# A change to a kernel

A Trainium2 kernel in raw Bass. Each change is traced through the code before it is run; then its result is given, and at the end why.

## The inputs

From the reference program:

~~~python
D_MODEL = 1024
BATCH = 1
SEQ = 1024
DEPTH = 1
DEC_BATCH = 8
DEC_SEQ = 1
PAST_LEN = 1024
PAGE_SIZE = 128
HEAD_DIM = 64
H_FOX = 6
H_SB = 6
FOX_W = H_FOX * HEAD_DIM
SB_W = H_SB * HEAD_DIM
D_LRU = D_MODEL - FOX_W - SB_W
LRU_BLOCKS = 4
LRU_BW = D_LRU // LRU_BLOCKS
LRU_C = 8.0
LRU_CONV = 4
D_FF = 2816
FFN_CONV = 3
Q_BLOCK = 128
DN_ALPHA = (2 * DEPTH) ** 0.25
DN_BETA = (8 * DEPTH) ** -0.25
LN_EPS = 1e-5
FGATE_BIAS = 3.0
IN_SIZES = (FOX_W, FOX_W, FOX_W, H_FOX, SB_W, SB_W, SB_W, D_LRU, D_LRU)
IN_SCALES = (1.0, 1.0, DN_BETA, 1.0, 1.0, 1.0, DN_BETA, 1.0, 1.0)
IN_SPLITS = tuple(int(v) for v in np.cumsum(IN_SIZES)[:-1])
kernel_name = "hybrid_fox_sb_rglru_step"
~~~

The reference program's inputs, by name, type and shape:

~~~text
x_prompt: float32 [1, 1024, 1024]
x_sample: float32 [8, 1, 1024]
cache_fox_k: float32 [1, 80, 128, 6, 64]
cache_fox_v: float32 [1, 80, 128, 6, 64]
cache_fox_logf: float32 [1, 80, 128, 6]
cache_sb_k: float32 [1, 80, 128, 6, 64]
cache_sb_v: float32 [1, 80, 128, 6, 64]
state_lru_h: float32 [1, 8, 256]
state_lru_conv: float32 [1, 8, 3, 256]
state_ffn_conv: float32 [1, 8, 2, 2816]
page_table: int32 [8, 8]
c_prompt: float32 [1, 1024]
c_sample: float32 [8, 1024]
w_ada: float32 [1, 1024, 6144]
b_ada: float32 [1, 6144]
w_in: float32 [1, 1024, 2822]
b_fgate: float32 [1, 6]
w_lru_conv: float32 [1, 4, 256]
b_lru_conv: float32 [1, 256]
w_rgate: float32 [1, 4, 64, 64]
b_rgate: float32 [1, 256]
w_igate: float32 [1, 4, 64, 64]
b_igate: float32 [1, 256]
lru_lambda: float32 [1, 256]
w_out: float32 [1, 1024, 1024]
ln1_g: float32 [1, 1024]
ln1_b: float32 [1, 1024]
w_up: float32 [1, 1024, 5632]
w_ffn_conv: float32 [1, 3, 2816]
b_ffn_conv: float32 [1, 2816]
w_down: float32 [1, 2816, 1024]
ln2_g: float32 [1, 1024]
ln2_b: float32 [1, 1024]
~~~

## The kernel

This version passes the check below. Parts that the changes do not touch are left out, as marked.

~~~python
import concourse.bass as bass
from concourse import mybir
from concourse.alu_op_type import AluOpType as ALU
from contextlib import ExitStack
F32 = mybir.dt.float32
F32R = mybir.dt.float32r
I32 = mybir.dt.int32
ACT = mybir.ActivationFunctionType
AX = mybir.AxisListType
ds = bass.ds
P = 128
def hybrid_step(nc, i, o):
    SEQ, D = i["x_prompt"].shape[1:]
    NB = i["x_sample"].shape[0]
    TOK = SEQ + NB
    NCH = 3
    CH = TOK // NCH
    KT = D // P
    TT = SEQ // P
    HD = i["cache_fox_k"].shape[4]
    H = i["cache_fox_k"].shape[3]
    W = H * HD
    WT = W // P
    DL = i["state_lru_h"].shape[2]
    LT = DL // P
    DFF = i["w_down"].shape[1]
    FT = DFF // P
    NPG = i["page_table"].shape[1]
    NPOOL = i["cache_fox_k"].shape[1]
    NC = NB + 1
    FQ, FK, FV, FG = 0, W, 2 * W, 3 * W
    SQ = FG + H
    SK, SV, XR = SQ + W, SQ + 2 * W, SQ + 3 * W
    XG = XR + DL
# ... lines 35 to 37 left out
    with ExitStack() as ctx:
        def sb(name, shape, dt=F32):
            return ctx.enter_context(nc.sbuf_tensor(name, shape, dt))
        def sem(name):
            return ctx.enter_context(nc.semaphore(name))
        def sems(name, n):
            return [sem(f"{name}{k}") for k in range(n)]
        qk_scr = nc.dram_tensor("qk_scr", [2, 2 * W, SEQ], F32).ap()
        f_scr = nc.dram_tensor("f_scr", [4, H, SEQ], F32).ap()
        sq_scr = nc.dram_tensor("sq_scr", [NB, 2 * W], F32).ap()
        psA = ctx.enter_context(nc.psum_tensor("psA", [P, 3, 512], F32))
        psB = ctx.enter_context(nc.psum_tensor("psB", [P, 3, 512], F32))
        psT = ctx.enter_context(nc.psum_tensor("psT", [P, 2, 512], F32))
# ... lines 51 to 55 left out
        NVA = 6 * KT + 4 * LT + 4 * LT + 2 * KT
        NVB = 4 * FT
        NVC = NB * 3 * LT + NB * LT
        NVD = NB * 2 * FT
        vecT = sb("vecT", [P, NVA + NVB + NVC + NVD])
        cT = sb("cT", [P, KT, NC])
        w_raw = sb("w_raw", [P, 4, KT, P])
        w_hi = sb("w_hi", [P, 2, KT, P], F32R)
        w_lo = sb("w_lo", [P, 2, KT, P], F32R)
# ... lines 65 to 70 left out
        def sbA(name, shape, dt=F32):
            return stA.enter_context(nc.sbuf_tensor(name, shape, dt))
# ... lines 73 to 85 left out
        A_ADA = 0
        A_WLC = 6 * KT
        A_BLC = A_WLC + 4 * LT
        A_BR = A_BLC + LT
        A_BI = A_BR + LT
        A_LAM = A_BI + LT
        A_L1G = A_LAM + LT
        A_L1B = A_L1G + KT
        A_WFC = NVA
        A_BFC = NVA + 3 * FT
        A_SLC = NVA + NVB
        A_SLH = A_SLC + NB * 3 * LT
        A_SFC = NVA + NVB + NVC
        st = ExitStack()
        def sb1(name, shape, dt=F32):
            return st.enter_context(nc.sbuf_tensor(name, shape, dt))
# ... lines 102 to 111 left out
        def sb2(name, shape, dt=F32):
            return st2.enter_context(nc.sbuf_tensor(name, shape, dt))
# ... lines 114 to 118 left out
        def sb3(name, shape, dt=F32):
            return st3.enter_context(nc.sbuf_tensor(name, shape, dt))
# ... lines 121 to 128 left out
        def sb4(name, shape, dt=F32):
            return st4.enter_context(nc.sbuf_tensor(name, shape, dt))
# ... lines 131 to 136 left out
        def sb5(name, shape, dt=F32):
            return st5.enter_context(nc.sbuf_tensor(name, shape, dt))
# ... lines 139 to 148 left out
        def sb6(name, shape, dt=F32):
            return st6.enter_context(nc.sbuf_tensor(name, shape, dt))
# ... lines 151 to 159 left out
        def sb7(name, shape, dt=F32):
            return st7.enter_context(nc.sbuf_tensor(name, shape, dt))
# ... lines 162 to 194 left out
        def sb8(name, shape, dt=F32):
            return st8.enter_context(nc.sbuf_tensor(name, shape, dt))
# ... lines 197 to 203 left out
        GMAX = 6
        GROUPS = []
# ... lines 206 to 209 left out
        def sb9(name, shape, dt=F32):
            return st9.enter_context(nc.sbuf_tensor(name, shape, dt))
# ... lines 212 to 220 left out
        def sbB(name, shape, dt=F32):
            return stB.enter_context(nc.sbuf_tensor(name, shape, dt))
# ... lines 223 to 268 left out
        s_lr = sem("s_lr")
# ... lines 270 to 276 left out
        g_wl = sems("g_wl", 2)
        g_wh = sem("g_wh")
        g_ws = sem("g_ws")
        g_pm = sem("g_pm")
# ... lines 281 to 321 left out
        s_b = sem("s_b")
# ... lines 323 to 351 left out
        F_STEPS = 2 * TT
        F_USES = [(s, b) for s in range(F_STEPS) for b in range(1 if s % TT < 4 else 2)]
        F_N = len(F_USES)
        def f_cum(s):
            return sum(1 for x, _ in F_USES if x <= s)
        B_ONE = [(c, kb, max(0, kb * P - 512 * c)) for c in range(2) for kb in range(4 * c + 3, -1, -1)]
        B_STEPS = [(par,) + x for x in B_ONE for par in range(2)]
        B_N = len(B_STEPS)
        B_LAST = [max(k for k, x in enumerate(B_STEPS) if x[0] == g % 2 and x[1] == g // 2) for g in range(4)]
        assert B_N % 4 == 0 and TT == 8
        SCALE = HD ** -0.5
        BIG = 40.0
        LN_EXP = "natural_log_exp_and_others"
        R_CONV = 7 * LT + 1
        R_LOGA = R_CONV + 4 + LT
        R_ONE = R_LOGA + 3
        R_COLS = R_ONE + 2 + LT + 2 + 1
        R_ROWS = R_COLS + 4
        D_SELF, D_MAX, D_MIN = 4, 8, 10
        D_FOX, D_SB, D_P = D_MIN + 3, D_MIN + 6, D_MIN + 7
        D_ACC = D_P + 1
        D_LAST = D_ACC + 4
        def y_bank(tt):
            return (psT[:, 0:2], psB[:, 1:3])[tt % 2]
        V_BANKS = [psA[:, 0], psA[:, 1], psA[:, 2], psB[:, 0], psB[:, 1], psB[:, 2], psT[:, 0], psT[:, 1]]
        def z_bank(k):
            return (psA[:, 0], psB[:, 0], psT[:, 0])[k % 3]
        block = ctx.enter_context(nc.Block())
        FG_N = 6 * WT
        ADA1 = 2 * KT * P // 512
        ADA2 = 4 * KT * P // 512
        ADA_IN = ADA2 - 2 * WT
        NSMALL = 16
        pools = (i["cache_fox_k"][0].rearrange("n t h d -> n t (h d)"),
                 i["cache_sb_k"][0].rearrange("n t h d -> n t (h d)"))
        ALPHA = 2.0 ** 0.25
        EPS = 1e-5
        NF = [sum(GROUPS[:k]) for k in range(len(GROUPS) + 1)]
        G_UP0 = [KT + 2 * NF[k] + KT * k for k in range(len(GROUPS))]
        G_DN0 = [KT + 2 * NF[k + 1] + KT * k for k in range(len(GROUPS))]
        w_out = i["w_out"][0].rearrange("(k p) n -> p k n", p=P)
# ... lines 393 to 399 left out
        def v_pages(engine, b, kind):
            for p in range(NPG):
                page = engine.value_load(table[0:1, ds(b * NPG + p, 1)], min_val=0, max_val=NPOOL - 1)
                engine.wait_ge(d_v, 2 * NPG * b + NPG * kind + p + 1)
                engine.dma_start(v_page[:, kind, p], vpools[kind][ds(page, 1)].rearrange("a t w -> (a t) w")).then_inc(s_vl[NPG * kind + p], 16)
        @block.sync
        def _(sp):
            small = 0
            def load(dst, src):
                nonlocal small
                small += 16
                sp.dma_start(dst, src).then_inc(s_small, 16)
            sp.dma_start(c_rows[0:1], i["c_prompt"]).then_inc(s_c, 16)
            sp.dma_start(c_rows[1:NC], i["c_sample"]).then_inc(s_c, 16)
# ... lines 414 to 435 left out
            for h in range(2):
                sp.dma_start(x_rows[:, h * TT // 2:(h + 1) * TT // 2], xv[:, h * TT // 2:(h + 1) * TT // 2]).then_inc(s_x[h], 16)
            def ada_load(n, slot):
                sp.wait_ge(s_amm, n - 1)
                sp.dma_start(w_ada1[:, slot], w_ada[:, :, ds(n * 512, 512)]).then_inc(s_al[slot], 16)
            def w_load(n, slot, col):
                sp.wait_ge(s_wlo, n + 1)
                sp.dma_start(w_raw[:, slot], w_in[:, :, ds(col, P)]).then_inc(s_wl[slot], 16)
            for n in range(2, ADA1):
                ada_load(n, n % 2)
# ... lines 446 to 449 left out
            def pages(u, b, kind):
                sp.wait_ge(s_km, 8 * u + 8)
                sp.dma_start(q_row[:, kind], sq_scr[ds(b, 1), kind * W:kind * W + W].to_broadcast([P, W])).then_inc(s_ql[kind], 16)
                for p in range(NPG):
                    page = sp.value_load(table[0:1, ds(b * NPG + p, 1)], min_val=0, max_val=NPOOL - 1)
                    sp.wait_ge(s_kfree, 8 * u + p + 1)
                    if kind == 0:
                        sp.dma_start(lf_pages[:, p, ds(b, 1), :].rearrange("p a h -> p (a h)"),
                                     i["cache_fox_logf"][0][ds(page, 1)].rearrange("a t h -> (a t) h")).then_inc(s_lf, 16)
                    sp.dma_start(k_page[:, p], pools[kind][ds(page, 1)].rearrange("a t w -> (a t) w")).then_inc(s_kl[p], 16)
            def q_tile(t, columns):
                for j in range(2):
                    w_load(2 * t + j + 2, j, columns[j])
                    ada_load(ADA1 + ADA_IN + 2 * t + j, j)
# ... lines 464 to 468 left out
            def kv_tile(t, columns):
                for j in range(4):
                    if columns[j] is None:
                        sp.wait_ge(s_wlo, FG_N + 1)
                        sp.dma_start(w_raw[:, 0, :, 0:H], w_in[:, :, FG:FG + H]).then_inc(s_wl[0], 16)
                    else:
                        w_load(2 * WT + 4 * t + j + 2, j % 2, columns[j])
                    if j == 0:
                        sp.wait_ge(s_sq, 16)
                    pages(4 * t + j, 2 * t + j // 2, j % 2)
# ... lines 479 to 494 left out
            def qkv_load(fox, t, par):
                hd = 2 * t + par
                row = hd * HD + (0 if fox else W)
                for half in range(2):
                    sp.dma_start(q_raw[half * HD:half * HD + HD, par], qk_scr[0, ds(row, HD)]).then_inc(s_hl[par], 16)
                    sp.dma_start(k_raw[half * HD:half * HD + HD, par], qk_scr[1, ds(row, HD)]).then_inc(s_hl[par], 16)
                v = o["p_fox_v" if fox else "p_sb_v"][0, 0].rearrange("(t p) h d -> p t h d", p=P)
                sp.dma_start(v_raw[:, par], v[:, :, ds(hd, 1)].rearrange("p t a d -> p t (a d)")).then_inc(s_hl[par], 16)
            def f_load(t, par):
                hd = 2 * t + par
                sp.dma_start(fq_rows[0:2, par].bitcast(F32), f_scr[0:2, ds(hd, 1)].rearrange("n a s -> n (a s)")).then_inc(s_fl[par], 16)
                sp.dma_start(fk_rows[2:4, par].bitcast(F32), f_scr[2:4, ds(hd, 1)].rearrange("n a s -> n (a s)")).then_inc(s_fl[par], 16)
# ... lines 507 to 515 left out
            for par in range(2):
                sp.wait_ge(s_b, par + 3)
                qkv_load(True, 1, par)
            with sp.Fori(1, WT - 1) as t:
                for par in range(2):
                    sp.wait_ge(s_b, 2 * t + par + 3)
                    f_load(t, par)
                    qkv_load(True, t + 1, par)
            for par in range(2):
                sp.wait_ge(s_b, 2 * WT - 2 + par + 3)
                f_load(WT - 1, par)
                qkv_load(False, 0, par)
            with sp.Fori(1, WT) as t:
                for par in range(2):
                    sp.wait_ge(s_b, H + 2 * t + par + 1)
                    qkv_load(False, t, par)
            sp.wait_ge(s_gw0, 1)
            for g, name in enumerate(("w_rgate", "w_igate")):
                bw = i[name].shape[2]
                for n in range(i[name].shape[1]):
                    r = n * bw % P
                    sp.dma_start(gate_w[r:r + bw, g, n * bw // P, r:r + bw], i[name][0, n]).then_inc(s_gw, 16)
            sp.dma_start(o["s_lru_conv"][0, :, 0:2], i["state_lru_conv"][0, :, 1:3]).then_inc(s_cc, 16)
            sp.dma_start(o["s_ffn_conv"][0, :, 0:1], i["state_ffn_conv"][0, :, 1:2]).then_inc(s_cc, 16)
            with sp.Fori(0, NB) as b:
                v_pages(sp, b, 0)
            sp.wait_ge(r_p, 5)
            sp.wait_ge(r_d, R_ROWS)
            sp.dma_start(o["p_lru_conv"][0, 0], lru_rows[0:3]).then_inc(s_lr, 16)
            sp.dma_start(o["p_lru_h"][0], lru_rows[3:4]).then_inc(s_lr, 16)
            sp.dma_start(o["s_lru_h"][0], lru_rows[4:4 + NB]).then_inc(s_lr, 16)
            sp.dma_start(o["s_lru_conv"][0, :, 2], lru_rows[4 + NB:4 + 2 * NB]).then_inc(s_lr, 16)
            def g_load(m, slot, src, nk=KT):
                sp.wait_ge(g_ws, m + 1)
                sp.dma_start(w_raw[:, slot, 0:nk], src).then_inc(g_wl[slot], 16)
            sp.wait_ge(s_b, 2 * H + 2)
            with sp.Fori(0, KT // 2) as t:
                for j in range(2):
                    g_load(2 * t + j, j, w_out[:, :, ds((2 * t + j) * P, P)])
            for j in range(2):
                g_load(KT + j, j, w_up[:, :, j * DFF:j * DFF + P])
            for tt in range(TT):
                if tt == 0:
                    sp.wait_ge(d_v, 2 * NPG * (NB + 1))
                    sp.wait_ge(s_lr, 64)
                    sp.wait_ge(d_d, D_LAST)
                    sp.wait_ge(d_t, 6)
                    sp.wait_ge(r_p, 5)
                if tt >= 2:
# ... lines 565 to 567 left out
            for k, gs in enumerate(GROUPS):
# ... lines 569 to 571 left out
                with sp.Fori(0, KT // 2) as t:
                    for j in range(2):
                        g_load(G_DN0[k] + 2 * t + j, j, w_down[:, NF[k]:NF[k] + gs, ds((2 * t + j) * P, P)], gs)
            sp.wait_ge(g_pm, G_DN0[-1] + KT + 2)
            sp.dma_start(ln2g[:], i["ln2_g"].to_broadcast([P, D])).then_inc(y_b, 16)
            sp.dma_start(ln2b[:], i["ln2_b"].to_broadcast([P, D])).then_inc(y_b, 16)
# ... lines 578 to 588 left out
            sp.wait_ge(y_fs, 32)
            sp.wait_ge(s_lr, 64)
            sp.wait_ge(s_cc, 32)
            sp.wait_ge(s_sq, 16 * 5)
        @block.gpsimd
        def _(pool):
# ... lines 595 to 608 left out
            nc.gpsimd.affine_select(out=tri[:, 1], in_=tri[:, 1], compare_op=ALU.is_ge, fill=0.0, base=-1,
                                    pattern=[[1, P]], channel_multiplier=-1).then_inc(s_const, 1)
            def unit(u, kind, round_):
                for p in range(NPG):
                    if p == 0:
                        pool.wait_ge(s_ql[kind], 16 * round_)
                    pool.wait_ge(s_kl[p], 16 * (u + 1))
                    last = nc.gpsimd.tensor_tensor(k_page[:, p], k_page[:, p], q_row[:, kind], ALU.mult)
                    last.then_inc(s_km, 1)
# ... lines 618 to 631 left out
            with pool.Fori(0, WT) as t:
                for x in range(B_N):
                    par, c, kb, q0 = B_STEPS[x]
                    pool.wait_ge(b_h, B_N * t + x + 1)
                    nc.gpsimd.tensor_tensor(w_lo2[:, x % 2, q0:512], z_w[:, x % 4, q0:512], w_hi2[:, x % 2, q0:512].bitcast(F32),
                                            ALU.subtract).then_inc(b_lo, 1)
            with pool.Fori(0, NB) as b:
                v_pages(pool, b, 1)
            for n in range(2 * KT):
                f, cols = n % KT, slice(n // KT * 512, n // KT * 512 + 512)
                pool.wait_ge(n_hi, n + 1)
                nc.gpsimd.tensor_tensor(acts_lo[:, f, cols], h2_full[:, n % 2], acts_hi[:, f, cols].bitcast(F32), ALU.subtract).then_inc(n_lo, 1)
            pool.wait_ge(y_b, 48)
            for tt in range(TT + 1):
# ... lines 646 to 649 left out
        def _(dve):
# ... lines 651 to 663 left out
            def mod_evict(n, chunk, bank):
                dve.wait_ge(s_atr, n + 1)
                nc.vector.tensor_tensor(modT[:, ds(4 * chunk, 4)], bank.rearrange("p (k c) -> p k c", c=NC),
                                        vecT[:, ds(4 * chunk, 4)].rearrange("p (k c) -> p k c", c=1).to_broadcast([P, 4, NC]),
                                        ALU.add).then_inc(s_aev, 1)
# ... lines 669 to 671 left out
            nc.vector.tensor_scalar(modT[:, KT:2 * KT], modT[:, KT:2 * KT], 1.0, None, ALU.add).then_inc(s_one, 1)
            def split(n, half, round_, cols=P):
                dve.wait_ge(s_wl[half], 16 * round_)
                dve.wait_ge(s_pm, n + 1)
                nc.vector.tensor_copy(w_hi[:, half, :, 0:cols], w_raw[:, half, :, 0:cols]).then_inc(s_whi, 1)
                dve.wait_ge(s_whi, n + 1)
                nc.vector.tensor_tensor(w_lo[:, half, :, 0:cols], w_raw[:, half, :, 0:cols], w_hi[:, half, :, 0:cols].bitcast(F32),
                                        ALU.subtract).then_inc(s_wlo, 1)
            split(0, 0, 1)
            for h in range(2):
                for f in range(KT):
# ... lines 683 to 686 left out
                    nc.vector.tensor_tensor(acts_lo[:, f, h * 512:h * 512 + 512], h_full[:, n % 2],
                                            acts_hi[:, f, h * 512:h * 512 + 512].bitcast(F32), ALU.subtract).then_inc(s_hlo, 1)
            dve.wait_ge(s_vt, 3)
            dve.wait_ge(s_one, 1)
# ... lines 691 to 699 left out
            def reduce(u, kind, b):
                for p in range(NPG):
                    dve.wait_ge(s_km, 8 * u + p + 1 + 2 * NPG)
                    nc.vector.tensor_reduce(scores[:, kind, p, ds(b, 1), :].rearrange("p a h -> p (a h)"),
                                            k_page[:, p].rearrange("p (h d) -> p h d", d=HD),
                                            AX.X, ALU.add).then_inc(s_kfree, 1)
# ... lines 706 to 715 left out
            V = nc.vector
            def step(ins):
                ins.then_inc(s_fc, 1)
            def gates_logit():
                dve.wait_ge(s_const, 2)
                V.tensor_copy(ident_r[:], ident[:])
                V.tensor_copy(mask_r[:], mask_f[:]).then_inc(s_cr, 1)
                dve.wait_ge(s_c, 48)
                dve.wait_ge(s_pe, FG_N + 3)
                step(V.tensor_scalar(fg_y[:], fgT, bfg[:, 0:1], -1.0, ALU.add, ALU.mult))
                dve.wait_ge(s_fc, 1)
                step(V.tensor_scalar(fg_e[:], fg_y[:], BIG, None, ALU.min))
            def gates_log():
                dve.wait_ge(s_fa, 2)
                step(V.tensor_tensor(fg_e[:], fg_e[:], fg_y[:], ALU.max))
                dve.wait_ge(s_fc, 3)
                step(V.tensor_scalar(lgT[:], fg_e[:], -1.0, None, ALU.mult))
            def gates_sum():
                dve.wait_ge(s_fc, 4)
                step(V.tensor_tensor_scan(fcum[:], ones[0:H].to_broadcast([H, SEQ]), lgT[:, 0:SEQ], 0.0, ALU.mult, ALU.add))
                dve.wait_ge(s_fc, 5)
                step(V.tensor_copy(fparts[:, 0], fcum[:]))
                dve.wait_ge(s_fc, 6)
                step(V.tensor_tensor(fparts[:, 1], fcum[:], fparts[:, 0].bitcast(F32), ALU.subtract))
                step(V.tensor_scalar(fparts[:, 2], fparts[:, 0].bitcast(F32), -1.0, None, ALU.mult))
                dve.wait_ge(s_fc, 7)
                step(V.tensor_scalar(fparts[:, 3], fparts[:, 1].bitcast(F32), -1.0, None, ALU.mult))
# ... lines 743 to 761 left out
            def build_qk(m, par):
                dve.wait_ge(s_hl[par], 16 * 5 * (m + 1))
                V.tensor_scalar(q_hi[:, par], q_raw[:, par], SCALE, None, ALU.mult)
                V.tensor_copy(k_st[:, par], k_raw[:, par]).then_inc(s_bh[par], 1)
                dve.wait_ge(s_bh[par], 2 * m + 1)
                V.scalar_tensor_tensor(out=q_lo[:, par], in0=q_raw[:, par], scalar=SCALE, in1=q_hi[:, par].bitcast(F32),
                                       op0=ALU.mult, op1=ALU.subtract)
                V.tensor_tensor(k_st[HD:P, par], k_raw[HD:P, par], k_st[HD:P, par].bitcast(F32), ALU.subtract)
            def build_v(m, par):
                V.tensor_copy(v_st[:, par, :, 0:HD], v_raw[:, par]).then_inc(s_bh[par], 1)
                dve.wait_ge(s_bh[par], 2 * m + 2)
                V.tensor_tensor(v_st[:, par, :, HD:2 * HD], v_raw[:, par], v_st[:, par, :, 0:HD].bitcast(F32), ALU.subtract).then_inc(s_b, 1)
            def build(m, par):
                build_qk(m, par)
                build_v(m, par)
            def out_bank(g, n, par, tile, q0, bank):
                r = slice(par * HD, par * HD + HD)
                dve.wait_ge(o_c, n + 1)
                V.tensor_tensor(o_sum[r], bank[0:HD], o_low[r], ALU.add).then_inc(o_x, 1)
                dve.wait_ge(o_x, n + 1)
                V.tensor_copy(acts_hi[r, ds(tile, 1), q0:q0 + 512].rearrange("p a n -> p (a n)"), o_sum[r]).then_inc(o_h, 1)
                dve.wait_ge(o_h, n + 1)
                V.tensor_tensor(acts_lo[r, ds(tile, 1), q0:q0 + 512].rearrange("p a n -> p (a n)"), o_sum[r],
                                acts_hi[r, ds(tile, 1), q0:q0 + 512].rearrange("p a n -> p (a n)").bitcast(F32), ALU.subtract).then_inc(o_l, 1)
            build(0, 0)
            dve.wait_ge(s_fs, 64)
            dve.wait_ge(s_lo_, 32)
            with dve.Fori(0, WT) as t:
                for s in range(F_STEPS + 5):
# ... lines 791 to 795 left out
                    if 1 <= s < F_STEPS + 1:
# ... lines 797 to 800 left out
                        nk = (x % TT + 1) * P
                        V.tensor_scalar(probs[:, x % 3, 0:nk], probs[:, x % 3, 0:nk], row_inv[:, x:x + 1], None, ALU.mult).then_inc(f_n, 1)
                    if 2 <= s < F_STEPS + 2:
                        x = s - 2
                        for u, (y, b) in enumerate(F_USES):
                            if y == x:
                                nb = min(4, x % TT + 1 - 4 * b)
                                dve.wait_ge(f_h, F_N * t + u + 1)
                                V.tensor_tensor(pt_lo[:, x % 2, 4 * b:4 * b + nb], psT[:, b, 0:nb * P].rearrange("p (k n) -> p k n", n=P),
                                                pt_hi[:, x % 2, 4 * b:4 * b + nb].bitcast(F32), ALU.subtract).then_inc(f_l, 1)
                    if s >= 7 and (s - 4) % 4 == 3:
                        g = (s - 4) // 4
# ... lines 813 to 819 left out
            def stick_breaking(t, last_one):
                for k in range(B_N + 5):
                    if k >= B_N and k < B_N + 2 and not last_one:
                        dve.wait_ge(b_z, B_N * t + B_N)
                        build_qk(WT + t + 1, k - B_N)
                    if k < B_N:
                        par, c, kb, q0 = B_STEPS[k]
                        dve.wait_ge(b_c, B_N * t + k + 1)
                        V.tensor_scalar(z_e[:, k % 3, q0:512], z_s[:, k % 4, q0:512], BIG, None, ALU.min).then_inc(b_m, 1)
                    if 2 <= k < B_N + 2:
                        x = k - 2
                        par, c, kb, q0 = B_STEPS[x]
                        dve.wait_ge(b_k, B_N * t + x + 1)
                        dve.wait_ge(b_lo, B_N * t + max(0, x - 3))
                        V.tensor_tensor(z_w[:, x % 4, q0:512], z_s[:, x % 4, q0:512], proj_ps[par][:, 2, q0:512], ALU.subtract).then_inc(b_t, 1)
                    if 4 <= k < B_N + 4:
                        x = k - 4
                        par, c, kb, q0 = B_STEPS[x]
                        dve.wait_ge(b_w, B_N * t + x + 1)
                        dve.wait_ge(b_o, B_N * t + max(0, x - 1))
                        V.tensor_copy(w_hi2[:, x % 2, q0:512], z_w[:, x % 4, q0:512]).then_inc(b_h, 1)
                    if 1 <= k < B_N + 1:
                        x = k - 1
                        par, c, kb, q0 = B_STEPS[x]
                        dve.wait_ge(b_l, B_N * t + x + 1)
                        V.tensor_tensor(z_sp[:, x % 4, q0:512], z_e[:, x % 3, q0:512], z_s[:, x % 4, q0:512], ALU.max).then_inc(b_s, 1)
                    for g in range(4):
                        if k == min(B_LAST[g] + 5, B_N + 4):
                            out_bank(g, 4 * WT + 4 * t + g, g % 2, WT + t, g // 2 * 512, proj_ps[g % 2][:, 1])
                if not last_one:
                    dve.wait_ge(b_o, B_N * t + B_N)
                    for par in range(2):
                        build_v(WT + t + 1, par)
            build(WT, 1)
            with dve.Fori(0, WT - 1) as t:
                stick_breaking(t, False)
            stick_breaking(WT - 1, True)
            V.memset(gate_w[:], 0.0).then_inc(s_gw0, 1)
            dd = 0
            def dstep(ins):
                nonlocal dd
                dd += 1
                ins.then_inc(d_d, 1)
                dve.wait_ge(d_d, dd)
            dstep(V.tensor_tensor(d_qk[:], smpT[:, 0:2 * WT:2], smpT[:, 2 * WT:6 * WT:4], ALU.mult))
            V.memset(d_hm[:], 0.0).then_inc(d_d, 1)
            dd += 1
            dve.wait_ge(d_d, dd)
            for t in range(WT):
                V.memset(d_hm[0:HD, t, 2 * t:2 * t + 1], 1.0)
# ... lines 870 to 910 left out
            def rstep(ins):
                nonlocal rd
                rd += 1
                ins.then_inc(r_d, 1)
                dve.wait_ge(r_d, rd)
# ... lines 916 to 932 left out
            def v_units(t):
                for i4 in range(NB // 2):
                    for kind in range(2):
                        u = NB * t + 2 * i4 + kind
                        dve.wait_ge(d_v, NPG * (u + 3))
                        dve.wait_ge(d_ac, u + 7)
                        b = NB // 2 * t + i4
                        V.scalar_tensor_tensor(out=d_acc[:, kind], in0=V_BANKS[2 * i4 + kind][0:R48, 0:W], scalar=d_grp[:, b:b + 1],
                                               in1=d_acc[:, kind], op0=ALU.mult, op1=ALU.add).then_inc(d_ac, 1)
# ... lines 942 to 956 left out
                rstep(V.tensor_tensor_scan(r_t[:, t, 0:SEQ], r_a[:, t, 0:SEQ], r_i[:, t, 0:SEQ], 0.0, ALU.mult, ALU.add))
            h0 = vecT[:, A_SLH:A_SLH + NB * LT].rearrange("p (b f) -> p f b", f=LT)
            rstep(V.tensor_tensor(r_t[:, :, SEQ:TOK], r_a[:, :, SEQ:TOK], h0, ALU.mult))
            rstep(V.tensor_tensor(r_t[:, :, SEQ:TOK], r_t[:, :, SEQ:TOK], r_i[:, :, SEQ:TOK], ALU.add))
            V.tensor_copy(lru_cols[:, :, 0:3], xrT[:, :, SEQ - 3:SEQ])
            V.tensor_copy(lru_cols[:, :, 3:4 + NB], r_t[:, :, SEQ - 1:TOK])
            rstep(V.tensor_copy(lru_cols[:, :, 4 + NB:4 + 2 * NB], xrT[:, :, SEQ:TOK]))
            assert rd == R_COLS
            dve.wait_ge(r_s, 10)
            rstep(V.tensor_tensor(r_xc[:], r_t[:], xgT[:], ALU.mult))
            rstep(V.tensor_copy(acts_hi[:, 2 * WT:KT], r_xc[:]))
            rstep(V.tensor_tensor(acts_lo[:, 2 * WT:KT], r_xc[:], acts_hi[:, 2 * WT:KT].bitcast(F32), ALU.subtract))
            v_units(1)
            dve.wait_ge(r_p, 5)
            rstep(V.tensor_copy(lru_rows[:], psA[0:4 + 2 * NB, 0, 0:DL]))
            assert rd == R_ROWS
            dve.wait_ge(d_t, 6)
            for kind in range(2):
                last = V.tensor_tensor(d_heads[:, kind], psB[:, 0, kind * WT * R48:(kind + 1) * WT * R48].rearrange("p (w b h) -> p w b h", w=WT, b=NB),
                                       d_hm[:].rearrange("p w (a h) -> p w a h", a=1).to_broadcast([P, WT, NB, H]), ALU.mult)
            dstep(last)
            dstep(V.tensor_reduce(d_out[:].rearrange("p w b -> p (w b)"), d_heads.rearrange("p e w b h -> p (e w b) h"), AX.X, ALU.add))
            dstep(V.tensor_copy(acts_hi[:, 0:2 * WT, SEQ:TOK], d_out[:]))
            dstep(V.tensor_tensor(acts_lo[:, 0:2 * WT, SEQ:TOK], d_out[:], acts_hi[:, 0:2 * WT, SEQ:TOK].bitcast(F32), ALU.subtract))
            assert dd == D_LAST
            dve.sem_inc(g_ws, 2)
            def g_split(m, slot, round_, nk=KT):
                dve.wait_ge(g_wl[slot], 16 * round_)
                dve.wait_ge(g_pm, m + 1)
                V.tensor_copy(w_hi[:, slot, 0:nk], w_raw[:, slot, 0:nk]).then_inc(g_wh, 1)
                dve.wait_ge(g_wh, m + 1)
                V.tensor_tensor(w_lo[:, slot, 0:nk], w_raw[:, slot, 0:nk], w_hi[:, slot, 0:nk].bitcast(F32), ALU.subtract).then_inc(g_ws, 1)
            def col(ap):
                return ap.rearrange("p a n -> p (a n)")
            dve.wait_ge(s_lr, 64)
            g_split(0, 0, 1)
            with dve.Fori(0, KT // 2) as t:
                for j in range(2):
                    m = 2 * t + j
                    g_split(m + 1, 1 - j, t + 1 + j)
                    dve.wait_ge(m_ev, m + 1)
                    V.tensor_tensor(resT[:, ds(m, 1), SEQ:TOK], proj_ps[j][:, 2:3, CH - NB:CH], modT[:, ds(2 * KT + m, 1), 1:NC], ALU.mult).then_inc(g_ev[j], 1)
            k1 = slice(4 * KT, 5 * KT)
            V.tensor_tensor(ln_f[:, 0], vecT[:, A_L1G:A_L1G + KT], modT[:, k1, 0], ALU.mult)
            V.tensor_tensor(ln_f[:, 1], vecT[:, A_L1B:A_L1B + KT], modT[:, k1, 0], ALU.mult)
            V.tensor_scalar(ln_f[:, 2], vecT[:, A_L1G:A_L1G + KT], ALPHA, None, ALU.mult)
            V.tensor_scalar(ln_f[:, 3], vecT[:, A_L1B:A_L1B + KT], ALPHA, None, ALU.mult).then_inc(n_k, 1)
            dve.wait_ge(n_k, 1)
            V.tensor_tensor(ln_f[:, 1], ln_f[:, 1], modT[:, 3 * KT:4 * KT, 0], ALU.add).then_inc(n_k, 1)
            def norm_rows(n, rows, src, sem_, sq, inc0):
                st = ln_st[0:rows, n % 2]
                for c in range(2):
                    last = V.bn_stats(st[:, 6 * c:6 * c + 6], src[:, 512 * c:512 * c + 512])
                last.then_inc(sem_, 1)
                dve.wait_ge(sem_, inc0 + 1)
                V.bn_aggr(st[:, 12:14], st[:, 0:12]).then_inc(sem_, 1)
                dve.wait_ge(sem_, inc0 + 2)
                V.tensor_scalar(st[:, 14:15], st[:, 13:14], EPS, None, ALU.add).then_inc(sem_, 1)
                dve.wait_ge(sq, n + 1)
                V.reciprocal(st[:, 15:16], st[:, 14:15]).then_inc(sem_, 1)
                dve.wait_ge(sem_, inc0 + 4)
            def halves(h):
                for f in range(KT):
                    n = h * KT + f
                    dve.wait_ge(n_h, n + 1)
                    V.tensor_copy(acts_hi[:, f, h * 512:h * 512 + 512], h2_full[:, n % 2]).then_inc(n_hi, 1)
            for tt in range(TT + 1):
# ... lines 1024 to 1030 left out
                src = psT[0:rows].rearrange("p a n -> p (a n)")
                V.scalar_tensor_tensor(out=x, in0=x, scalar=ALPHA, in1=src, op0=ALU.mult, op1=ALU.add).then_inc(n_r, 1)
                dve.wait_ge(n_r, 6 * tt + 1)
                norm_rows(tt, rows, x, n_r, n_q, 6 * tt + 1)
# ... lines 1035 to 1037 left out
                st = ln_st[0:rows, tt % 2]
                V.tensor_scalar(dst, x, st[:, 12:13], st[:, 15:16], ALU.subtract, ALU.mult).then_inc(n_r, 1)
                if tt == 3:
                    halves(0)
            halves(1)
            dve.wait_ge(n_b, 2 * KT + 1)
            def over_b(ap):
                return ap.rearrange("p (k a) -> p k a", a=1).to_broadcast([P, KT, NB])
# ... lines 1046 to 1056 left out
            dve.wait_ge(n_s, 5)
            V.tensor_tensor(acts_lo[:, :, SEQ:TOK], hs2[:, 1], acts_hi[:, :, SEQ:TOK].bitcast(F32), ALU.subtract).then_inc(n_s, 1)
            dve.wait_ge(n_s, 6)
            sfc = vecT[:, A_SFC:A_SFC + NVD].rearrange("p (b k f) -> p b k f", k=2, f=FT)
            def wc(n, F):
                return vecT[:, ds(A_WFC + n * FT + F, 1)]
            def conv(k, F):
                dve.wait_ge(g_ev[0], KT // 2 * (k + 1) + F + 2)
                V.tensor_scalar(u_c[:], u_a[:], wc(2, F), vecT[:, ds(A_BFC + F, 1)], ALU.mult, ALU.add).then_inc(u_d, 1)
                dve.wait_ge(u_d, 3 * F + 1)
                for n in (1, 0):
                    d = 2 - n
                    V.scalar_tensor_tensor(out=u_c[:, d:SEQ], in0=u_a[:, 0:SEQ - d], scalar=wc(n, F), in1=u_c[:, d:SEQ], op0=ALU.mult, op1=ALU.add)
                    V.scalar_tensor_tensor(out=u_c[:, SEQ:TOK], in0=sfc[:, :, n, ds(F, 1)].rearrange("p b a -> p (b a)"), scalar=wc(n, F),
                                           in1=u_c[:, SEQ:TOK], op0=ALU.mult, op1=ALU.add).then_inc(u_d, 1)
                    if n == 1:
                        dve.wait_ge(u_d, 3 * F + 2)
            def gated(k, f, F):
                dve.wait_ge(u_g_, F + 1)
                dve.wait_ge(g_pm, G_UP0[k] + 2 * f + 4)
                V.tensor_tensor(u_g[:].rearrange("p (c n) -> p c n", c=NCH), u_g[:].rearrange("p (c n) -> p c n", c=NCH),
                                psB[:, :, 0:CH], ALU.mult).then_inc(g_ev[1], 1)
                dve.wait_ge(g_ev[1], KT // 2 * (k + 1) + F + 2)
                V.tensor_copy(g_hi[:, ds(f, 1)], u_g[:].rearrange("p (a n) -> p a n", a=1)).then_inc(u_h, 1)
                dve.wait_ge(u_h, F + 1)
                V.tensor_tensor(g_lo[:, ds(f, 1)], u_g[:].rearrange("p (a n) -> p a n", a=1), g_hi[:, ds(f, 1)].bitcast(F32), ALU.subtract).then_inc(u_l, 1)
            def up(k, f):
                F = NF[k] + f
                round_ = KT // 2 * (k + 1) + F + 1
                g_split(G_UP0[k] + 2 * f + 1, 1, round_)
                if not (isinstance(f, int) and f == 0):
                    gated(k, f - 1, F - 1)
                g_split(G_UP0[k] + 2 * f + 2, 0, round_ + 1)
                conv(k, F)
            def down(k, t, last):
                for j in range(2):
                    m = 2 * t + j
                    M = G_DN0[k] + m
# ... lines 1095 to 1097 left out
                    gate = modT[:, ds(5 * KT + m, 1), 0:1].rearrange("p a n -> p (a n)")
                    dve.wait_ge(g_pm, M + 3)
                    acc = resT[:, ds(m, 1)].rearrange("p a n -> p (a n)")
                    V.scalar_tensor_tensor(out=acc[:, 0:2 * CH].rearrange("p (c n) -> p c n", c=2), in0=proj_ps[j][:, 0:2, 0:CH], scalar=gate,
# ... lines 1102 to 1104 left out
                    V.tensor_tensor(g_tmp[:], proj_ps[j][:, 2, CH - NB:CH], modT[:, ds(5 * KT + m, 1), 1:NC].rearrange("p a n -> p (a n)"),
                                    ALU.mult).then_inc(g_ev[j], 1)
                    dve.wait_ge(g_ev[j], round_ + 1)
                    V.tensor_tensor(acc[:, SEQ:TOK], acc[:, SEQ:TOK], g_tmp[:], ALU.add).then_inc(u_s, 1)
                    dve.wait_ge(u_s, KT * k + m + 1)
# ... lines 1110 to 1138 left out
        def _(act):
            act.wait_ge(s_csil, 1)
            nc.scalar.activation(c_rows, c_half, ACT.Tanh).then_inc(s_ctanh, 1)
            def mod_rows(n, slot, bank):
                act.wait_ge(s_amm, n + 1)
                if not isinstance(n, int) or n >= 2:
                    act.wait_ge(s_atr, n - 1)
                nc.scalar.activation(ada_rows[:, slot], bank[0:NC], ACT.Copy).then_inc(s_arow, 1)
# ... lines 1147 to 1159 left out
            def evict(n, half, dst, rows=P, samples=False):
                act.wait_ge(s_pm, n + 3)
                if samples:
                    nc.scalar.activation(smpT[:, ds(n, 1), :].rearrange("p a b -> p (a b)"), proj_ps[half][:, NCH - 1, CH - NB:CH], ACT.Copy)
                nc.scalar.activation(dst.rearrange("p (c n) -> p c n", c=NCH), proj_ps[half][0:rows, :, 0:CH], ACT.Copy).then_inc(s_pe, 1)
# ... lines 1165 to 1179 left out
            def tok_evict(t, j):
                m = 4 * t + j
                act.wait_ge(s_tt, m + 2)
                act.wait_ge(s_so[j % 2], 16 * (2 * t + j // 2))
                nc.scalar.activation(tok_out[:, j % 2].rearrange("p (a t) n -> p a (t n)", a=2), psT[:], ACT.Copy).then_inc(s_te, 1)
                act.wait_ge(s_te, m + 2)
                act.dma_start(toks[j][:, :, ds(P * t, P)], tok_out[:, j % 2]).then_inc(s_so[j % 2], 16)
# ... lines 1187 to 1212 left out
            def low_half(n, par, bank):
                act.wait_ge(o_x, n)
                nc.scalar.activation(o_low[par * HD:par * HD + HD], bank[HD:P], ACT.Copy).then_inc(o_c, 1)
# ... lines 1216 to 1260 left out
            A = nc.scalar
# ... lines 1262 to 1274 left out
            act.wait_ge(r_d, R_CONV)
            for g in range(2):
                for t in range(LT):
                    act.wait_ge(r_p, 2 * g + t + 1)
                    A.activation((r_t, r_i)[g][:, t].rearrange("p (c n) -> p c n", c=NCH), proj_ps[t][:, :, 0:CH], ACT.Tanh,
                                 bias=r_c[:, g, t:t + 1], scale=0.5).then_inc(r_s, 1)
            act.wait_ge(r_d, R_LOGA)
            A.activation(r_a[:], r_t[:], ACT.Exp).then_inc(r_s, 1)
            A.activation(r_h[:], r_t[:], ACT.Tanh).then_inc(r_s, 1)
            act.wait_ge(r_d, R_ONE)
            A.activation(r_h[:], r_h[:], ACT.Sqrt).then_inc(r_s, 1)
            A.activation(xgT[:], xgT[:], ACT.Gelu_apprx_tanh).then_inc(r_s, 1)
            act.wait_ge(s_lr, 64)
            act.wait_ge(d_d, D_LAST)
            act.wait_ge(d_v, 2 * NPG * (NB + 1))
            with act.Fori(0, KT // 2) as t:
                for j in range(2):
                    m = 2 * t + j
                    act.wait_ge(g_pm, m + 3)
                    A.activation(resT[:, ds(m, 1)].rearrange("p a (c n) -> p (a c) n", c=NCH), proj_ps[j][:, :, 0:CH], ACT.Identity,
                                 scale=modT[:, ds(2 * KT + m, 1), 0:1].rearrange("p a n -> p (a n)")).then_inc(m_ev, 1)
            def roots(n, rows, d, q, count):
                act.wait_ge(d, count)
                A.activation(ln_st[0:rows, n % 2, 14:15], ln_st[0:rows, n % 2, 14:15], ACT.Sqrt).then_inc(q, 1)
            act.wait_ge(n_k, 2)
# ... lines 1300 to 1312 left out
            for k, gs in enumerate(GROUPS):
                with act.Fori(0, gs) as f:
                    F = NF[k] + f
                    act.wait_ge(g_pm, G_UP0[k] + 2 * f + 3)
                    act.wait_ge(u_d, 3 * F)
                    A.activation(ffn_cols[:, ds(F, 1)].rearrange("p a n -> p (a n)"), psA[:, 2, CH - NB - 2:CH], ACT.Copy)
# ... lines 1319 to 1331 left out
        def _(pe):
# ... lines 1333 to 1348 left out
            def ada(w, dst):
                for k in range(KT):
                    last = nc.tensor.matmul(dst[0:NC], cT[:, k], w[:, k], start=k == 0, stop=k == KT - 1)
                last.then_inc(s_amm, 1)
            def ada_turn(slot, dst):
                for m in range(4):
                    last = nc.tensor.transpose(dst[:, m * NC:(m + 1) * NC], ada_rows[:, slot, m * P:(m + 1) * P], ident[0:NC, 0:NC])
                last.then_inc(s_atr, 1)
# ... lines 1357 to 1390 left out
            def project(n, half, cols=P):
                pe.wait_ge(s_wlo, n + 3)
                pe.wait_ge(s_pe, n + 1)
                for k in range(KT):
                    for w, a in ((w_hi, acts_hi), (w_hi, acts_lo), (w_lo, acts_hi)):
                        for c in range(NCH):
                            last = nc.tensor.matmul(proj_ps[half][0:cols, c, 0:CH], w[:, half, k, 0:cols], a[:, k, c * CH:(c + 1) * CH],
                                                    start=k == 0 and w is w_hi and a is acts_hi, stop=k == KT - 1 and w is w_lo)
                last.then_inc(s_pm, 1)
# ... lines 1400 to 1418 left out
            def to_tokens(t, j):
                pe.wait_ge(s_pe, 2 * WT + 4 * t + j + 3)
                pe.wait_ge(s_te, 4 * t + j + 1)
                for q in range(TT):
                    last = nc.tensor.transpose(psT[:, q // 4, q % 4 * P:q % 4 * P + P], tile_out[:, j % 2, q * P:(q + 1) * P], ident[:])
                last.then_inc(s_tt, 1)
# ... lines 1425 to 1446 left out
            with pe.Fori(0, WT) as t:
                for s in range(F_STEPS + 3):
                    if s < F_STEPS:
                        par, qb = s // TT, s % TT
                        if qb == 0:
                            pe.wait_ge(s_b, 2 * t + par + 3)
                            pe.wait_ge(s_fl[par], 32 * (t + 1))
                        pe.wait_ge(f_e, F_STEPS * t + max(0, s - 1))
# ... lines 1455 to 1486 left out
            with pe.Fori(0, WT) as t:
                pe.wait_ge(s_b, H + 2 * t + 4)
                for k in range(-1, B_N + 5):
                    if k + 1 < B_N:
# ... lines 1491 to 1548 left out
            def v_products(t):
                for i4 in range(NB // 2):
                    for kind in range(2):
                        if (t, 2 * i4 + kind) == (0, 7):
                            pe.wait_ge(d_d, D_ACC)
                        for p in range(NPG):
                            pe.wait_ge(s_vl[NPG * kind + p], 16 * (NB // 2 * t + i4 + 1))
                            nc.tensor.matmul(V_BANKS[2 * i4 + kind][0:R48, 0:W], d_p[:, kind, p], v_page[:, kind, p],
                                             start=p == 0, stop=p == NPG - 1).then_inc(d_v, 1)
            v_products(0)
            pe.wait_ge(r_d, R_CONV)
            pe.wait_ge(s_gw, 16 * 8)
            pe.wait_ge(d_ac, 8 + NB)
            for g in range(2):
                for t in range(LT):
                    if g == 1:
                        pe.wait_ge(r_s, 3 + t)
                    for c in range(NCH):
                        last = nc.tensor.matmul(proj_ps[t][:, c, 0:CH], gate_w[:, g, t], r_xc[:, t, c * CH:(c + 1) * CH], start=True, stop=True)
                    last.then_inc(r_p, 1)
            pe.wait_ge(r_s, 6)
            v_products(1)
            pe.wait_ge(d_ac, 8 + 2 * NB)
            for kind in range(2):
                for v in range(WT):
                    at = (kind * WT + v) * R48
                    last = nc.tensor.transpose(psB[:, 0, at:at + R48], d_acc[:, kind, v * P:(v + 1) * P], ident[0:R48, 0:R48])
            last.then_inc(d_t, 1)
            pe.wait_ge(r_d, R_COLS)
            for t in range(LT):
                last = nc.tensor.transpose(psA[0:4 + 2 * NB, 0, t * P:(t + 1) * P], lru_cols[:, t], ident[:])
            last.then_inc(r_p, 1)
            pe.wait_ge(r_d, R_ROWS)
            pe.wait_ge(d_d, D_LAST)
            pe.wait_ge(o_l, 4 * 2 * WT)
            def g_project(m, half, round_, hi, lo, nk=KT, gated_=None):
                pe.wait_ge(g_ws, m + 3)
                pe.wait_ge(g_ev[half], round_)
                for k in range(nk):
                    if k == nk - 1 and gated_ is not None:
                        pe.wait_ge(u_l, gated_)
                    for w, a in ((w_hi, hi), (w_hi, lo), (w_lo, hi)):
                        for c in range(NCH):
                            last = nc.tensor.matmul(proj_ps[half][:, c, 0:CH], w[:, half, k], a[:, k, c * CH:(c + 1) * CH],
                                                    start=k == 0 and w is w_hi and a is hi, stop=k == nk - 1 and w is w_lo)
                last.then_inc(g_pm, 1)
            pe.sem_inc(g_pm, 2)
            pe.sem_inc(g_ev[0], 1)
            pe.sem_inc(g_ev[1], 1)
            with pe.Fori(0, KT // 2) as t:
                for j in range(2):
                    g_project(2 * t + j, j, t + 1, acts_hi, acts_lo)
            for j in range(2):
                pe.wait_ge(g_ev[j], KT // 2 + 1)
            def to_rows(tt, dst, src):
                cols = slice(tt * P, tt * P + P) if tt < TT else slice(SEQ, TOK)
                for f in range(KT):
                    last = nc.tensor.transpose(dst[0:cols.stop - cols.start, f // 4, f % 4 * P:f % 4 * P + P], src[:, f, cols], ident[:])
                return last
# ... lines 1608 to 1652 left out
_INS = ["x_prompt", "x_sample", "cache_fox_k", "cache_fox_v", "cache_fox_logf", "cache_sb_k", "cache_sb_v",
# ... lines 1654 to 1656 left out
def _out_shapes(a):
    d, b, s = a["w_in"].shape[0], a["x_prompt"].shape[0], a["x_prompt"].shape[1]
    nb = a["x_sample"].shape[0]
    h, hd = a["cache_fox_k"].shape[3:]
    dl, ff = a["state_lru_h"].shape[2], a["w_down"].shape[1]
    out = [("y_prompt", a["x_prompt"].shape), ("y_sample", a["x_sample"].shape)]
    for pre, n, t in (("p", b, s), ("s", nb, 1)):
        out += [(pre + "_fox_k", (d, n, t, h, hd)), (pre + "_fox_v", (d, n, t, h, hd)), (pre + "_fox_logf", (d, n, t, h)),
                (pre + "_sb_k", (d, n, t, h, hd)), (pre + "_sb_v", (d, n, t, h, hd)), (pre + "_lru_h", (d, n, dl)),
                (pre + "_lru_conv", (d, n, a["state_lru_conv"].shape[2], dl)), (pre + "_ffn_conv", (d, n, a["state_ffn_conv"].shape[2], ff))]
    return out
def kernel(**inputs):
# ... lines 1669 to 1673 left out
    ins = {n: nc.dram_tensor(f"in_{n}", arrays[f"in_{n}"].shape, mybir.dt.from_np(arrays[f"in_{n}"].dtype), kind="ExternalInput").ap()
           for n in _INS}
    shapes = _out_shapes({n: arrays[f"in_{n}"] for n in _INS})
    outs = {n: nc.dram_tensor(f"out_{n}", list(s), F32, kind="ExternalOutput").ap() for n, s in shapes}
# ... lines 1678 to 1681 left out
~~~

## The check

Each version is built for the chip and then run in the instruction-level simulator with its race detector on. The run must end, and the outputs must be finite and agree with the reference within bounds. A version can fail by a data race, a semaphore race, a deadlock, NaN or inf, wrong values, a read of memory that it has not written, or a refusal by the build. The simulator fills memory that was never written with NaN and refuses most reads of bytes that still belong to an earlier tile. The race detector takes semaphore waits and drains, with what follows from them, as order. Queue order serves between TensorE's matmuls and transposes, except in the row-tile case below; on another engine it does not order a compute instruction's write after an earlier compute instruction's read, whatever the distance. It also counts as data races, when nothing orders them, two engines on one PSUM bank and 32-partition quadrant, reads included; two matmuls from different row tiles of one tiling mode into one bank and quadrant; and two Pool instructions in which different Q7 cores both read or both write the same 16 partitions, the cores being counted from each operand's start partition. A wait on an engine's compute instruction covers its earlier compute instructions. Most reads of SBUF or PSUM bytes last written under another tensor's name are refused, padding included.

## Change 1, to the kernel above

~~~diff
--- before.py
+++ after.py
@@ -537,6 +537,12 @@
                     sp.dma_start(gate_w[r:r + bw, g, n * bw // P, r:r + bw], i[name][0, n]).then_inc(s_gw, 16)
             sp.dma_start(o["s_lru_conv"][0, :, 0:2], i["state_lru_conv"][0, :, 1:3]).then_inc(s_cc, 16)
             sp.dma_start(o["s_ffn_conv"][0, :, 0:1], i["state_ffn_conv"][0, :, 1:2]).then_inc(s_cc, 16)
+            def g_load(m, slot, src, nk=KT):
+                sp.wait_ge(g_ws, m + 1)
+                sp.dma_start(w_raw[:, slot, 0:nk], src).then_inc(g_wl[slot], 16)
+            sp.wait_ge(s_b, 2 * H + 2)
+            for j in range(2):
+                g_load(j, j, w_out[:, :, j * P:j * P + P])
             with sp.Fori(0, NB) as b:
                 v_pages(sp, b, 0)
             sp.wait_ge(r_p, 5)
@@ -545,11 +551,7 @@
             sp.dma_start(o["p_lru_h"][0], lru_rows[3:4]).then_inc(s_lr, 16)
             sp.dma_start(o["s_lru_h"][0], lru_rows[4:4 + NB]).then_inc(s_lr, 16)
             sp.dma_start(o["s_lru_conv"][0, :, 2], lru_rows[4 + NB:4 + 2 * NB]).then_inc(s_lr, 16)
-            def g_load(m, slot, src, nk=KT):
-                sp.wait_ge(g_ws, m + 1)
-                sp.dma_start(w_raw[:, slot, 0:nk], src).then_inc(g_wl[slot], 16)
-            sp.wait_ge(s_b, 2 * H + 2)
-            with sp.Fori(0, KT // 2) as t:
+            with sp.Fori(1, KT // 2) as t:
                 for j in range(2):
                     g_load(2 * t + j, j, w_out[:, :, ds((2 * t + j) * P, P)])
             for j in range(2):
@@ -966,6 +968,14 @@
             rstep(V.tensor_tensor(r_xc[:], r_t[:], xgT[:], ALU.mult))
             rstep(V.tensor_copy(acts_hi[:, 2 * WT:KT], r_xc[:]))
             rstep(V.tensor_tensor(acts_lo[:, 2 * WT:KT], r_xc[:], acts_hi[:, 2 * WT:KT].bitcast(F32), ALU.subtract))
+            dve.sem_inc(g_ws, 2)
+            def g_split(m, slot, round_, nk=KT):
+                dve.wait_ge(g_wl[slot], 16 * round_)
+                dve.wait_ge(g_pm, m + 1)
+                V.tensor_copy(w_hi[:, slot, 0:nk], w_raw[:, slot, 0:nk]).then_inc(g_wh, 1)
+                dve.wait_ge(g_wh, m + 1)
+                V.tensor_tensor(w_lo[:, slot, 0:nk], w_raw[:, slot, 0:nk], w_hi[:, slot, 0:nk].bitcast(F32), ALU.subtract).then_inc(g_ws, 1)
+            g_split(0, 0, 1)
             v_units(1)
             dve.wait_ge(r_p, 5)
             rstep(V.tensor_copy(lru_rows[:], psA[0:4 + 2 * NB, 0, 0:DL]))
@@ -979,17 +989,8 @@
             dstep(V.tensor_copy(acts_hi[:, 0:2 * WT, SEQ:TOK], d_out[:]))
             dstep(V.tensor_tensor(acts_lo[:, 0:2 * WT, SEQ:TOK], d_out[:], acts_hi[:, 0:2 * WT, SEQ:TOK].bitcast(F32), ALU.subtract))
             assert dd == D_LAST
-            dve.sem_inc(g_ws, 2)
-            def g_split(m, slot, round_, nk=KT):
-                dve.wait_ge(g_wl[slot], 16 * round_)
-                dve.wait_ge(g_pm, m + 1)
-                V.tensor_copy(w_hi[:, slot, 0:nk], w_raw[:, slot, 0:nk]).then_inc(g_wh, 1)
-                dve.wait_ge(g_wh, m + 1)
-                V.tensor_tensor(w_lo[:, slot, 0:nk], w_raw[:, slot, 0:nk], w_hi[:, slot, 0:nk].bitcast(F32), ALU.subtract).then_inc(g_ws, 1)
             def col(ap):
                 return ap.rearrange("p a n -> p (a n)")
-            dve.wait_ge(s_lr, 64)
-            g_split(0, 0, 1)
             with dve.Fori(0, KT // 2) as t:
                 for j in range(2):
                     m = 2 * t + j
@@ -1284,7 +1285,6 @@
             act.wait_ge(r_d, R_ONE)
             A.activation(r_h[:], r_h[:], ACT.Sqrt).then_inc(r_s, 1)
             A.activation(xgT[:], xgT[:], ACT.Gelu_apprx_tanh).then_inc(r_s, 1)
-            act.wait_ge(s_lr, 64)
             act.wait_ge(d_d, D_LAST)
             act.wait_ge(d_v, 2 * NPG * (NB + 1))
             with act.Fori(0, KT // 2) as t:
@@ -1567,6 +1567,7 @@
                         last = nc.tensor.matmul(proj_ps[t][:, c, 0:CH], gate_w[:, g, t], r_xc[:, t, c * CH:(c + 1) * CH], start=True, stop=True)
                     last.then_inc(r_p, 1)
             pe.wait_ge(r_s, 6)
+            pe.sem_inc(g_pm, 2)
             v_products(1)
             pe.wait_ge(d_ac, 8 + 2 * NB)
             for kind in range(2):
@@ -1592,7 +1593,6 @@
                             last = nc.tensor.matmul(proj_ps[half][:, c, 0:CH], w[:, half, k], a[:, k, c * CH:(c + 1) * CH],
                                                     start=k == 0 and w is w_hi and a is hi, stop=k == nk - 1 and w is w_lo)
                 last.then_inc(g_pm, 1)
-            pe.sem_inc(g_pm, 2)
             pe.sem_inc(g_ev[0], 1)
             pe.sem_inc(g_ev[1], 1)
             with pe.Fori(0, KT // 2) as t:
~~~

### Trace

1. Hunks, in order.
- SP: `g_load`, `sp.wait_ge(s_b, 2 * H + 2)` and the loads m = 0, 1 move ahead of the `v_pages(sp, b, 0)` loop. Touches `g_ws`, `g_wl`, `w_raw` slots 0, 1.
- SP: the `w_out` loop starts at t = 1.
- DVE: `dve.sem_inc(g_ws, 2)`, `g_split` and `g_split(0, 0, 1)` move ahead of `v_units(1)`. Touches `g_ws`, `g_wl[0]`, `g_pm`, `g_wh`, `w_hi`, `w_lo`.
- DVE: the old copies go, with `dve.wait_ge(s_lr, 64)`.
- ACT: `act.wait_ge(s_lr, 64)` is removed.
- PE: `pe.sem_inc(g_pm, 2)` is added before `v_products(1)`.
- PE: the old `pe.sem_inc(g_pm, 2)` is removed.

2. Constants. D = 1024, KT = 8, NB = 8, H = 6, W = 384, WT = 3, DL = 1024 − 768 = 256, LT = 2, NPG = 1024 / 128 = 8. R_CONV = 15, R_LOGA = 21, R_ONE = 24, R_COLS = 31, R_ROWS = 35. The hoisted SP wait is `s_b` >= 14.

3. SP order after the change: wait `s_b` >= 14; `g_load(0, 0)` waits `g_ws` >= 1; `g_load(1, 1)` waits `g_ws` >= 2; then the loop b = 0..7 of `v_pages(sp, b, 0)`. The wait sits on the SP sequencer before `dma_start`; the Trainium skill, "DMA: Bandwidth & Descriptors", states that any semaphore wait happens on the issuing sequencer before dispatch. So no kind-0 V page is issued until `g_ws` reaches 2.

4. Who raises `g_ws`? The printed increments are `dve.sem_inc(g_ws, 2)` and the `.then_inc(g_ws, 1)` in `g_split`. Could an earlier seed already hold it at 1 or more? `g_project` waits `g_ws` >= m + 3: for m = 0 that is 3, being seed 2 plus the first split. Any earlier credit would let that wait pass before the split in the passing code, so the count is 0 until DVE's seed. SP depends on DVE reaching the new position.

5. What does DVE pass before that position? Just above it stand `dve.wait_ge(r_s, 10)` and three `rstep`s. ACT's increments of `r_s`: four Tanh (g = 0, 1; t = 0, 1), Exp, Tanh, Sqrt, Gelu, eight in the printed lines. Does 8 agree with 10? PE waits `r_s` >= 3 + t before g = 1 reuses `proj_ps[t]`, so the first Tanh is count 3 and two counts come earlier; the four Tanh are 3..6 (matching `pe.wait_ge(r_s, 6)`), Exp 7, Tanh 8, Sqrt 9, Gelu 10. So 10 needs all four gate activations.

6. The first gate activation has `act.wait_ge(r_p, 2 * g + t + 1)`, `r_p` >= 1 for g = 0, t = 0, and >= 4 for g = 1, t = 1. `r_p` comes from PE's gate matmuls, `last.then_inc(r_p, 1)`, four counts, the fifth from the `lru_cols` transposes, which agrees with `wait_ge(r_p, 5)`.

7. PE reaches the gate matmuls only after `v_products(0)`. Its first trip, i4 = 0, kind = 0, p = 0, executes `pe.wait_ge(s_vl[0], 16 * (0 + 0 + 1))`, `s_vl[0]` >= 16. Who increments `s_vl[0..7]`? In `v_pages` the index is `NPG * kind + p`; Pool calls `v_pages(pool, b, 1)`, indices 8..15; indices 0..7 come from `v_pages(sp, b, 0)` alone. That loop is now behind the wait of step 3.

8. The chain closes on itself: SP waits `g_ws` >= 1; `g_ws` needs DVE past `r_s` >= 10; `r_s` needs ACT past `r_p` >= 1..4; `r_p` needs PE past `s_vl[0]` >= 16; `s_vl[0]` needs SP past its `g_ws` wait. Each link is a blocking wait in one engine's program order, so no schedule breaks it. In the original, SP issued all eight `v_pages` trips before any `g_load`.

9. `s_b` >= 14. `build_v` raises `s_b`; PE's last stick-breaking trip waits H + 2·2 + 4 = 14, in a phase that precedes `v_products`. This wait is met without the V pages and SP proceeds to the `g_ws` wait.

10. Hoisted `g_split(0, 0, 1)`: needs `g_wl[0]` >= 16 and `g_pm` >= 1. The moved PE seed of 2 follows `pe.wait_ge(r_s, 6)`, itself beyond `v_products(0)`; never reached. Counts for the rest: SP t = 1..3 gives m = 2..7, slot 0 reaching 16·4 at m = 6, as `g_split(6, 0, 4)` at t = 2, j = 1 expects. The totals are unchanged.

11. Removed `s_lr` waits. They ordered DVE's and ACT's writes of `resT` after the four DMAs out of `lru_rows`. Whether the two share bytes is decided in allocation lines that are left out. Those writes lie after the block in step 8 and never run.

12. Does any new access run before the block? The hoisted DMA into `w_raw` is behind `g_ws` >= 1, the split behind the seed, the `g_pm` increment behind `v_products(0)`. None executes, so no new race can be reported first. Operands and shapes are those of the old calls; `w_out[:, :, j * P:j * P + P]` is [128, 8, 128], matching `w_raw[:, slot, 0:8]`.

13. Weighing. The cycle of step 8 is certain on every schedule and is met at the first V product. The possible race from the dropped `s_lr` waits comes later and is unreachable. The forecast is a deadlock, with SP on `g_ws` and PE on `s_vl[0]`.

Verdict before the run: it deadlocks (chance of passing: 2 in 100).

### Result

The version deadlocked.

~~~text
DeadlockException: Deadlock detected!
simulate(): machine quiescent with 50 timeline(s) still parked — deadlock:
  core 0 I-12400: parked on SemWait { wait: SyncWait { sync_type: semaphore, id: 174, ant_name: Some("d_v"), wait_mode: sem_ge_reg, wait_value: None, wait_reg: Some("Pool_tmp_3163") }, receive_overhead_ns: 8 }
  core 0 I-2343: parked on SemWait { wait: SyncWait { sync_type: semaphore, id: 179, ant_name: Some("g_ws"), wait_mode: sem_ge_imm, wait_value: Some(1), wait_reg: None }, receive_overhead_ns: 0 }
  core 0 I-5178: parked on SemWait { wait: SyncWait { sync_type: semaphore, id: 174, ant_name: Some("d_v"), wait_mode: sem_ge_imm, wait_value: Some(24), wait_reg: None }, receive_overhead_ns: 11 }
  core 0 I-7549: parked on SemWait { wait: SyncWait { sync_type: semaphore, id: 152, ant_name: Some("r_p"), wait_mode: sem_ge_imm, wait_value: Some(1), wait_reg: None }, receive_overhead_ns: 8 }
[cut]
~~~

## Trying a fix

Step 8 found it: SP is parked on `g_ws` >= 1, ACT on `r_p` >= 1; the message is cut. The `g_ws` seed must precede DVE's `r_s` wait; beside the `gate_w` memset it keeps the hoist. The dropped ACT `s_lr` wait may guard `resT` over `lru_rows`; the allocation lines are left out.

~~~diff
--- before.py
+++ after.py
@@ -857,4 +857,5 @@
                 stick_breaking(t, False)
             stick_breaking(WT - 1, True)
+            dve.sem_inc(g_ws, 2)
             V.memset(gate_w[:], 0.0).then_inc(s_gw0, 1)
             dd = 0
@@ -969,5 +970,4 @@
             rstep(V.tensor_copy(acts_hi[:, 2 * WT:KT], r_xc[:]))
             rstep(V.tensor_tensor(acts_lo[:, 2 * WT:KT], r_xc[:], acts_hi[:, 2 * WT:KT].bitcast(F32), ALU.subtract))
-            dve.sem_inc(g_ws, 2)
             def g_split(m, slot, round_, nk=KT):
                 dve.wait_ge(g_wl[slot], 16 * round_)
@@ -1286,4 +1286,5 @@
             A.activation(r_h[:], r_h[:], ACT.Sqrt).then_inc(r_s, 1)
             A.activation(xgT[:], xgT[:], ACT.Gelu_apprx_tanh).then_inc(r_s, 1)
+            act.wait_ge(s_lr, 64)
             act.wait_ge(d_d, D_LAST)
             act.wait_ge(d_v, 2 * NPG * (NB + 1))
~~~

DVE now seeds `g_ws` before any gate work, so SP loads both slots and issues the V pages. `s_b` >= 14 still orders the loads after the old splits, and all totals stay. ACT waits for `s_lr` before the first `resT` write, and DVE's writes follow through `m_ev`. The risk left is an earlier write of `w_raw` or `w_hi` against a left-out use, which seems small. Chance of passing: 86 in 100.

The patched version passed the check.

The run confirms that the earlier `g_ws` seed cures the cycle with the hoist kept; the patched version was not run on a chip. The purpose of the restored `act.wait_ge(s_lr, 64)` was guessed from left-out allocation lines, so it may be more order than needed, and it gives up that part of the change. Issuing both hoisted loads after SP's V-page loop would also break the cycle, but lose their lead over the pages.

## Why change 1 failed

The rule comes from the code: a wait blocks its engine's program order, so the count it needs must not depend on anything that engine issues later. In the original, SP's V-page loop stood before every `g_load`, so the pages never waited for the seed.

A chip would hang too (not run): the Trainium skill, "Debugging Trainium Hangs", lists unsatisfiable semaphore waits as a cause of hangs.

The trace in hindsight. Steps 7 and 8 decided it, and they hold. Step 8's link through `r_s` >= 10 is a true dependency, but DVE likely parks earlier, on `d_v` >= 24, which is `NPG * (u + 3)` at u = 0, a shorter loop that the trace did not follow; the `v_units(0)` call is left out. Step 4 inferred that no left-out line seeds `g_ws`, and the wait parked on `g_ws` >= 1 confirms it and that SP had passed the `s_b` wait of step 9. Step 5's two earlier `r_s` counts remain an inference. Step 11 left open whether the removed `s_lr` waits matter. The patched version restores ACT's and leaves DVE's out; its pass does not show whether the restored one is needed.

To carry over. When a load and its wait are hoisted above a loop of DMAs on the same queue, follow the increment that meets the wait back through every engine and check that none of them needs a DMA of that loop. A seeding `sem_inc` has to move at least as early as the wait it opens requires.
